# A change to a kernel

A Trainium2 kernel in raw Bass. Each change is traced through the code before it is run; then its result is given, and at the end why.

## The inputs

From the reference program:

~~~python
D_MODEL = 1024
BATCH = 1
SEQ = 256
DEPTH = 1
DEC_BATCH = 8
DEC_SEQ = 8
PAST_LEN = 1024
PAGE_SIZE = 128
GLA_HEADS = 4
GLA_DK = D_MODEL // 2 // GLA_HEADS
GLA_DV = D_MODEL // GLA_HEADS
GLA_LOWRANK = 16
GLA_GATE_NORM = 16.0
GLA_CHUNK = 16
MOBA_HEADS = 8
MOBA_HD = 64
MOBA_BLOCK = 256
MOBA_TOPK = 3
MOBA_QCHUNK = 16
ROPE_THETA = 10000.0
N_EXPERTS = 32
TOP_K = 4
D_FF = D_MODEL
SWIGLU_LIMIT = 7.0
SWIGLU_ALPHA = 1.702
MOE_BLOCK = 128
EPS = 1e-6
GLA_KW = GLA_HEADS * GLA_DK
GLA_VW = GLA_HEADS * GLA_DV
MOBA_W = MOBA_HEADS * MOBA_HD
IN_SPLITS = (GLA_KW, GLA_KW, GLA_VW, GLA_VW, GLA_LOWRANK, MOBA_W, MOBA_W, MOBA_W, D_MODEL, D_MODEL)
IN_WIDTH = 2 * GLA_KW + 2 * GLA_VW + GLA_LOWRANK + 3 * MOBA_W + 2 * D_MODEL
kernel_name = 'hybrid_gla_moba_moe_decode_step'
_drawn_inputs = setup_inputs
def setup_inputs(seed: int = 0) -> dict:
    key = jax.random.key(seed)
    ks = jax.random.split(key, 32)
    n_pages = PAST_LEN // PAGE_SIZE
    n_used = DEC_BATCH * n_pages
    n_pool = n_used + (n_used + 3) // 4
    def nrm(k, shape, scale):
        return jax.random.normal(k, shape, jnp.float32) * scale
    D = D_MODEL
    return {
        'x_prompt': nrm(ks[0], (BATCH, SEQ, D), 1.0),
        'x_sample': nrm(ks[1], (DEC_BATCH, DEC_SEQ, D), 1.0),
        'cache_k': nrm(ks[2], (DEPTH, n_pool, PAGE_SIZE, MOBA_HEADS, MOBA_HD), 1.0),
        'cache_v': nrm(ks[3], (DEPTH, n_pool, PAGE_SIZE, MOBA_HEADS, MOBA_HD), 1.0),
        'state_gla': nrm(ks[4], (DEPTH, DEC_BATCH, GLA_HEADS, GLA_DK, GLA_DV), 1.0),
        'page_table': jax.random.permutation(ks[5], n_pool)[:n_used].reshape(DEC_BATCH, n_pages).astype(jnp.int32),
        'c_prompt': nrm(ks[6], (BATCH, D), 1.0),
        'c_sample': nrm(ks[7], (DEC_BATCH, D), 1.0),
        'w_ada': nrm(ks[8], (DEPTH, D, 6 * D), D ** -0.5),
        'b_ada': nrm(ks[9], (DEPTH, 6 * D), 0.01),
        'g_norm1': 1.0 + nrm(ks[10], (DEPTH, D), 0.02),
        'w_in': nrm(ks[11], (DEPTH, D, IN_WIDTH), D ** -0.5),
        'w_gla_a2': nrm(ks[12], (DEPTH, GLA_LOWRANK, GLA_KW), GLA_LOWRANK ** -0.5),
        'b_gla_a2': nrm(ks[13], (DEPTH, GLA_KW), 0.1),
        'g_gla_head': 1.0 + nrm(ks[14], (DEPTH, GLA_DV), 0.02),
        'w_proj_gla': nrm(ks[15], (DEPTH, GLA_VW, D), GLA_VW ** -0.5),
        'w_proj_moba': nrm(ks[16], (DEPTH, MOBA_W, D), MOBA_W ** -0.5),
        'w_out': nrm(ks[17], (DEPTH, D, D), D ** -0.5),
        'g_norm2': 1.0 + nrm(ks[18], (DEPTH, D), 0.02),
        'w_router': nrm(ks[19], (DEPTH, D, N_EXPERTS), D ** -0.5),
        'b_router': nrm(ks[20], (DEPTH, N_EXPERTS), 0.01),
        'w_gate_up': nrm(ks[21], (DEPTH, N_EXPERTS, D, 2 * D_FF), D ** -0.5),
        'b_gate_up': nrm(ks[22], (DEPTH, N_EXPERTS, 2 * D_FF), 0.01),
        'w_down': nrm(ks[23], (DEPTH, N_EXPERTS, D_FF, D), D_FF ** -0.5),
        'b_down': nrm(ks[24], (DEPTH, N_EXPERTS, D), 0.01),
        'g_final': 1.0 + nrm(ks[25], (D,), 0.02),
    }
def setup_inputs(seed=0):
    import zlib
    import numpy as np
    out = dict(_drawn_inputs(seed))
    spreads = {}
    factors = {'g_norm1': 2.721,
     'g_gla_head': 3.607,
     'b_gate_up': 38.225,
     'b_down': 55.177,
     'g_final': 7.639,
     'g_norm2': 3.526,
     'b_router': 6.247}
    for name, (base, spread) in spreads.items():
        noise = np.random.default_rng([zlib.crc32(name.encode()), seed]).standard_normal(out[name].shape)
        drawn = base * np.exp(spread * noise) if base else spread * noise
        out[name] = __import__('jax').numpy.asarray(drawn.astype(out[name].dtype))
    for name, factor in factors.items():
        out[name] = (out[name] * factor).astype(out[name].dtype)
    return out
~~~

## The kernel

This version passes the check below. Parts that the changes do not touch are left out, as marked.

~~~python
from contextlib import ExitStack
import concourse.bass as bass
from concourse import mybir
F32 = mybir.dt.float32
I32 = mybir.dt.int32
U32 = mybir.dt.uint32
ACT = mybir.ActivationFunctionType
ALU = mybir.AluOpType
AX = mybir.AxisListType.X
P = 128
D = 1024
KD = D // P
NP_TOK, NB, LS = 256, 8, 8
NS_TOK = NB * LS
T = NP_TOK + NS_TOK
TILES = ((0, 128), (128, 128), (256, 64))
GH, DK, DV = 4, 128, 256
# ... lines 18 to 23 stand in the diff
PAGE, NPAGES = 128, 8
BLOCK = 256
NBLK = PAGE * NPAGES // BLOCK
NEG = -1e30
GATE_NORM = 16.0
LEVELS = (16, 32, 64)
CLAMP = 38.0 * GATE_NORM
EPS = 1e-6
NE, TOPK = 32, 4
BT = 64
NX = 19
NCOL = 52
FREE = 1024
LIMIT, ALPHA = 7.0, 1.702
C_GQ, C_GK, C_GV, C_GR, C_GA = 0, 512, 1024, 2048, 3072
C_MQ, C_MK, C_MV, C_BA, C_BB = 3088, 3600, 4112, 4624, 5648
# ... lines 40 to 53 left out
def constants():
# ... lines 55 to 70 left out
    half = HD // 2
# ... lines 72 to 92 left out
        self.engine, self.sem, self.fixed, self.local, self.loop, self.per = engine, sem, 0, 0, None, 0
# ... lines 94 to 103 left out
def decoder_layer(nc, x_prompt, x_sample, cache_k, cache_v, state_gla, page_table, c_prompt, c_sample,
# ... lines 105 to 107 left out
    with ExitStack() as ctx:
# ... lines 109 to 138 left out
        oTm = part(mem, o + 9472, PAIRS, T)
# ... lines 140 to 143 left out
        mqT = part(mem, o + 13312, PAIRS, T)
        mkT = part(mem, o + 14592, PAIRS, T)
        mv_tok = part(mem, o + 15872, 3, MH * HD)
# ... lines 147 to 153 left out
        raw = part(mem, g0 + 3072, MH * HD)
# ... lines 155 to 157 left out
        rot = part(mem, g0, 2, 3, MH * HD)
# ... lines 159 to 161 left out
        om_tok = part(mem, g0 + 2304, 2, MH * HD)
        kTs = part(mem, g0, PAIRS, PAGE * NPAGES)
# ... lines 164 to 166 left out
        qs = part(mem, g0 + 6336, PAIRS, 32)
# ... lines 168 to 267 left out
        ps = ctx.enter_context(nc.psum_tensor("ps", [P, 8, 512], F32))
# ... lines 269 to 278 left out
        fm_ps, fm_sb, gr_sb, tm_ps, tm_sb = (sem(n) for n in ("fm_ps", "fm_sb", "gr_sb", "tm_ps", "tm_sb"))
        gla_d, gla_a, q128_sb = sem("gla_d"), sem("gla_a"), sem("q128_sb")
        kt_ps, kt_sb, km_sb, qm_sb, att_ps, att_sb, d_ps, s_new, o_part = (
            sem(n) for n in ("kt_ps", "kt_sb", "km_sb", "qm_sb", "att_ps", "att_sb", "d_ps", "s_new", "o_part"))
        o_sq, o_inv, o_norm, ot_ps, ot_sb, s_first = (sem(n) for n in ("o_sq", "o_inv", "o_norm", "ot_ps", "ot_sb", "s_first"))
        ms_ps, ms_max, ms_exp, mt_ps, mt_sb, mo_ps, mo_sb, mot_ps, mot_sb = (
            sem(n) for n in ("ms_ps", "ms_max", "ms_exp", "mt_ps", "mt_sb", "mo_ps", "mo_sb", "mot_ps", "mot_sb"))
# ... lines 286 to 312 left out
        for c, c0 in enumerate((C_GV, C_GV + 512, C_MQ, C_MK, C_MV)):
            w2d[N_TM[c]] = (w_in2, c0)
        for c in range(2):
            w2d[N_GR[c]], w2d[N_BA + c], w2d[N_BA + 2 + c] = (w_in2, C_GR + 512 * c), (w_in2, C_BA + 512 * c), (w_in2, C_BB + 512 * c)
        for n, w, c0 in ((N_PROJ, w_proj_gla, 512), (N_PROJ + 2, w_out, 0), (N_PROJ + 3, w_out, 512)):
            w2d[n] = (w[0], c0)
# ... lines 319 to 351 left out
        def _(sp):
# ... lines 353 to 357 left out
            def load(n):
                if n >= PRE:
                    sp.wait_ge(*used[n - PRE])
                if n in w2d:
                    w, c0 = w2d[n]
                    sp.dma_start(item(n), w[:, c0:c0 + 512].rearrange("(k p) n -> p k n", p=P)).then_inc(land[n % PRE], 16)
# ... lines 364 to 472 left out
        def _(pe):
# ... lines 474 to 492 left out
            def ada(g, q):
                if q == 0 and g:
                    pe.wait_ge(mod_done, g)
                elif q == 0:
                    pe.wait_ge(cT_sb, 1)
                wait_item(pe, N_ADA[g][q])
                w = ring[:, N_ADA[g][q] % PRE, :].rearrange("p (k n) -> p k n", k=2)
                for k in range(2):
                    for j in range(4):
                        last = mm(ps[32 * j:32 * j + 32, 3 if g == 2 else 6, :], scT[:, 2 * q + k, :], w[:, k, 512 * j:512 * j + 512],
                                  start=q == 0 and k == 0, stop=q == 3 and k == 1)
                last.then_inc(ada_ps, 1)
# ... lines 505 to 509 left out
            for q in range(4):
                ada(0, q)
            ada_rows(0)
            def fm_free(n):
                if n >= 3:
                    pe.wait_ge(fm_sb, n - 2)
# ... lines 516 to 534 left out
            pe.wait_ge(fm_sb, 1)
# ... lines 536 to 538 left out
            for c in range(5):
# ... lines 540 to 545 left out
                            last = mm(ps[0:n, 3 + t, :], hT[:, k, t0:t0 + n], item(N_TM[c])[:, k, :], start=k == 0, stop=k == KD - 1)
                            continue
                        for f in range(2):
                            last = mm(ps[64 * f:64 * f + 64, 5, 0:256], hT[:, k, t0:t0 + n], item(N_TM[c])[:, k, 256 * f:256 * f + 256],
                                      start=k == 0, stop=k == KD - 1)
                    last.then_inc(tm_ps, 1)
                    if c == 4 and t == 0:
                        ada_rows(1)
                if c < 4:
                    ada(1, c)
            fm_item(13, N_GR[0])
            fm_item(17, N_GR[1])
            pe.wait_ge(tm_sb, 12)
            for j in range(8):
                which, p = divmod(j, 4)
                fm_free(21 + j)
# ... lines 562 to 568 stand in the diff
                t, h = divmod(u, GH)
                cols = slice(t * P, (t + 1) * P)
                if u == 1:
                    pe.wait_ge(kt_sb, 1)
                elif u > 1:
                    pe.wait_ge(att_sb, u if u >= GH else u - 1)
                for j, (kk, qq) in enumerate(((ekT, eqT), (elT, e0T), (k32, q32), (k64, q64))):
                    last = mm(ps[:, SCORE_BANKS[u], j * P:(j + 1) * P], kk[:, h, cols], qq[:, h, cols], start=True, stop=True)
                last.then_inc(att_ps, 1)
            def o_and_delta(u):
                t, h = divmod(u, GH)
                values = v_tok[:, t, h * DV:(h + 1) * DV]
                pe.wait_ge(att_sb, u + 1)
                if u >= 2:
                    pe.wait_ge(o_norm, u - 1)
                if t:
# ... lines 585 to 588 left out
                pe.wait_ge(kt_sb, 3)
                if u >= 2:
                    pe.wait_ge(s_first, min(u - 1, GH))
                if u > GH + 1:
                    pe.wait_ge(s_new, u - 1 - GH)
                mm(ps[:, u % 2, 0:DV], k_tok[:, t, h * DK:(h + 1) * DK], values, start=True, stop=True).then_inc(d_ps, 1)
            def o_transposes(t):
                n = TILES[t][1]
                pe.wait_ge(o_norm, GH * (t + 1))
                if t:
                    pe.wait_ge(ot_sb, t)
                for m in range(KD):
                    to = ps[:, 7 if m < 4 else 2, (m % 4) * n:(m % 4 + 1) * n]
                    if t < 2:
                        last = tr(to, o_tok[:, m * P:(m + 1) * P])
                    else:
# ... lines 605 to 610 stand in the diff
                        last = tr(ps[:, (2, 7)[t], h * DK:(h + 1) * DK], k128[:, h, t0:t0 + n])
# ... lines 612 to 623 stand in the diff
            def sample_scores(h):
                n, s0 = NS_TOK, slice(NP_TOK, T)
                pe.wait_ge(att_sb, 2 * GH + h)
                mm(ps[0:n, 4, 0:n], ekT[:, h, s0], eqT[:, h, s0], start=True, stop=True).then_inc(att_ps, 1)
            def sample_out(h):
                u = 2 * GH + h
                pe.wait_ge(att_sb, u + 1)
                pe.wait_ge(qm_sb, h + 1)
                pe.wait_ge(o_norm, u - 1)
                for j in range(4):
                    mm(ps[32 * j:32 * j + 32, 5 + u % 2, 0:DV], att_s[:, u % 2, 32 * j:32 * j + 32], v_tok[:, 2, h * DV:(h + 1) * DV],
                       start=True, stop=False)
                for a in range(2):
                    for j in range(4):
                        c = 2 * j + a
                        prior = ring[:, (N_S0 + c // 4) % PRE, ((c % 4) * GH + h) * DV:((c % 4) * GH + h + 1) * DV]
                        last = mm(ps[32 * j:32 * j + 32, 5 + u % 2, 0:DV], qm[:, h % 2, c, :], prior, start=False, stop=a == 1)
                last.then_inc(o_part, 1)
            def sample_deltas(h, a):
                pe.wait_ge(km_sb, h + 1)
                for i in range(4 * a, 4 * a + 4):
                    rows = slice(32 * (i % 4), 32 * (i % 4) + 32)
                    pe.wait_ge(s_new, max(GH, GH + 8 * h + i - 3))
                    if h == 0 and i == 2:
                        pe.wait_ge(ot_sb, 2)
                    mm(ps[:, DELTA_BANKS[i % 4], 0:DV], km[rows, h % 2, a, :], v_tok[rows, 2, h * DV:(h + 1) * DV],
                       start=True, stop=True).then_inc(d_ps, 1)
            def gate_steps(n, bank, k0, k1):
                it, m = N_BA + (n - 29) // 4, (n - 29) % 4
                if k0 == 0:
                    wait_item(pe, it)
                    pe.wait_ge(fm_sb, n if bank == 3 else n - 1)
                    if n == 42:
                        pe.wait_ge(ms_max, MH)
                for k in range(k0, k1):
                    last = mm(ps[:, bank, 0:T], item(it)[:, k, m * P:(m + 1) * P], hT[:, k, :], start=k == 0, stop=k == KD - 1)
                if k1 == KD:
                    last.then_inc(fm_ps, 1)
            sample_scores(0)
            wait_item(pe, N_S0)
            wait_item(pe, N_S0 + 1)
            sample_out(0)
            ada_rows(2)
            o_transposes(1)
            pe.wait_ge(mod_done, 3)
# ... lines 669 to 689 stand in the diff
                    pe.wait_ge(mt_sb, h - 1)
                for j in range(3):
                    last = tr(ps[:, 4 + h % 2, j * P:(j + 1) * P], pexp[:, h % 2, j * P:(j + 1) * P])
                last.then_inc(mt_ps, 1)
            def prompt_values(h):
                pe.wait_ge(mt_sb, h + 1)
                if h >= 2:
                    pe.wait_ge(mo_sb, h - 1)
                bank, hs = 6 + h % 2, slice(h * HD, (h + 1) * HD)
                mm(ps[:, bank, 0:HD], ptp[:, h % 2, 0:P], mv_tok[:, 0, hs], start=True, stop=True)
# ... lines 700 to 723 stand in the diff
                for t in range(2):
                    last = tr(ps[:, 4 + p // 2, (p % 2) * 256 + t * P:(p % 2) * 256 + (t + 1) * P], om_tok[:, t, p * P:(p + 1) * P])
            last.then_inc(mot_ps, 1)
            gate_steps(42, gate_bank(42), 4, KD)
            def probs_copied(n):
                pe.wait_ge(cp_a, n)
                pe.wait_ge(cp_d, n)
            TURN_STEPS = ((0, 0, 8), (1, 0, 8), (2, 0, 4), (2, 4, 8), (3, 0, 4), (3, 4, 8))
            def cache_keys(b, half, par, j0=0, j1=2 * PAIRS):
                nk = N_CACHE + 2 * par
                pe.wait_ge(land[nk % PRE], half * (16 * NPAGES) + landed[nk])
                for jj in range(j0, j1):
                    p, f = divmod(jj, 2)
                    if jj >= 3:
                        pe.wait_ge(kt2_sb, b * 8 + jj - 2)
                    for q in range(4):
                        last = tr(ps[:, jj % 3, q * P:(q + 1) * P], item(nk)[:, 4 * f + q, p * P:(p + 1) * P])
                    last.then_inc(kt2_ps, 1)
            def cache_scores(b):
                pe.wait_ge(kt2_sb, b * 8 + 8)
                pe.wait_ge(q_sb, b + 1)
                for f in range(2):
                    for p in range(PAIRS):
                        mm(ps[32 * p:32 * p + 32, 4 + f, :], qs[:, p, :], kTs[:, p, 512 * f:512 * f + 512], start=True, stop=True)
                for p in range(PAIRS):
                    last = mm(ps[32 * p:32 * p + 32, 6, 0:NS_TOK], qs[:, p, :], mkT[:, p, NP_TOK:T], start=True, stop=True)
# ... lines 750 to 757 left out
            def cache_values(b, half, par):
                nv = N_CACHE + 2 * par + 1
                pe.wait_ge(v_land[par], (half + 1) * (16 * NPAGES))
                for j in range(NPAGES + 1):
                    for p in range(PAIRS):
                        if j < NPAGES:
                            last = mm(ps[32 * p:32 * p + 32, 7, 0:P], pts[:, j, 32 * p:32 * p + 32], item(nv)[:, j, p * P:(p + 1) * P],
                                      start=j == 0, stop=False)
                        else:
                            last = mm(ps[32 * p:32 * p + 32, 7, 0:P], pto[:, 32 * p:32 * p + 32],
                                      mv_tok[:, 2, p * P:(p + 1) * P], start=False, stop=True)
                last.then_inc(co_ps, 1)
            def cache_out(b):
                pe.wait_ge(co_sb, b + 1)
                tr(ps[:, 7, 0:P], osm).then_inc(cot_ps, 1)
            def turn_steps(n, k0, k1):
                if k0 == 0:
# ... lines 775 to 780 stand in the diff
                    last.then_inc(pj_ps, 1)
            def project(n):
                which, m = divmod(n, KD)
                it = N_PROJ + (0 if which == 0 else 1 if which == 1 else 2 + m // 4)
                wait_item(pe, it)
                pe.wait_ge(pj_sb, n - 3)
                kc = PAIRS if which == 1 else KD
                w = ring[:, it % PRE, :].rearrange("p (k n) -> p k n", k=kc)
                src = (oTg, oTm, hT)[which]
                bank = ps[:, n % 4, 0:T]
                c0 = m * P if which == 1 else (m % 4) * P
                for k in range(kc):
                    if n == 16:
                        pe.wait_ge(pj_sb, 9 + k)
                    last = mm(bank, w[:, k, c0:c0 + P], src[:, k, :], start=k == 0, stop=k == kc - 1)
                last.then_inc(pj_ps, 1)
            pe.sem_inc(cot_sb, 1)
            pe.wait_ge(fm_sb, 42)
            cache_keys(0, 0, 0, 0, 4)
            gate_steps(43, gate_bank(43), 0, 4)
            cache_keys(0, 0, 0, 4, 8)
            gate_steps(43, gate_bank(43), 4, KD)
            pe.wait_ge(mot_sb, 2)
            cache_scores(0)
# ... lines 805 to 811 stand in the diff
                cache_keys(b + 1, half + par, 1 - par)
                pe.wait_ge(cot_sb, b)
                cache_values(b - 1, half + par - 1, 1 - par)
                turn_steps(*TURN_STEPS[b - 1])
                cache_probs(b, b * 8 + 16)
                cache_out(b - 1)
            for b in range(1, NB - 1):
                cache_turn(b, b // 2, b % 2)
            cache_scores(NB - 1)
            probs_copied(NB - 1)
            for n in range(4, 7):
                project(n)
            pe.wait_ge(cot_sb, NB - 1)
            cache_values(NB - 2, NB // 2 - 1, 0)
            pe.wait_ge(pj_sb, 7)
            cache_probs(NB - 1, NB * 8)
# ... lines 828 to 850 left out
            def x_rows(t, f, bank):
                t0, n = TILES[t]
                for q in range(4):
                    last = tr(ps[0:n, bank, q * P:(q + 1) * P], xT[:, 4 * f + q, t0:t0 + n])
# ... lines 855 to 886 left out
            for tt in range(3):
                nn, cols = TILES[tt][1], slice(NE * (tt + 1), 4 * NE)
# ... lines 889 to 904 left out
                    last.then_inc(h2t_ps, 1)
            pe.wait_ge(gate_x_sb, 1)
            for f in range(2):
                for q in range(4):
                    last = mm(ps[0:NS_TOK, 6 + f, q * P:(q + 1) * P], gate_x[:, 4 * f + q, :], ident, start=True, stop=True)
                last.then_inc(row_ps, 1)
            def gather(par, n):
                pe.wait_ge(hot_sb, n + 1)
                for t, (_, rows) in enumerate(TILES):
                    for f in range(2):
                        last = mm(ps[64 * f:64 * f + 64, 0, :], hot[par][0:rows, t, :], h2_tok[0:rows, t, 512 * f:512 * f + 512],
                                  start=t == 0, stop=t == 2)
                last.then_inc(xg_ps, 1)
            def tokens_t(n):
                pe.wait_ge(xg_sb, n + 1)
                for j in range(4):
# ... lines 921 to 928 stand in the diff
            def gate_up(n, weights):
                pe.wait_ge(xe_sb, n + 1)
                for s in range(PRE):
                    pe.wait_ge(land[s], weights + land0[s])
                    w = ring[:, s, :].rearrange("p (k n) -> p k n", k=2)
                    for k in range(2):
                        for q in range(4):
                            out = ps[64 * (q % 2):64 * (q % 2) + 64, 2 + q // 2, :]
                            last = mm(out, xeT[:, 2 * (s % 2) + k, s // 2, :], w[:, k, 512 * q:512 * q + 512], start=False, stop=s == 3 and k == 1)
                    last.then_inc(slot_used, 1)
            def act_t(n):
                pe.wait_ge(act_sb, n + 1)
                for c in range(4):
                    last = tr(ps[:, 1, c * P:(c + 1) * P], act_m[:, c:c + 4 * P - 3:4])
                last.then_inc(at_ps, 1)
            def down(n, weights, copied):
# ... lines 945 to 954 left out
            def combine(par, t, bank, done, y=None):
                t0, n = TILES[t]
                y = y_out[par] if y is None else y
                for f in range(2):
                    rows = slice(64 * f, 64 * f + 64)
                    last = mm(ps[0:n, bank + f, :], spread[par][rows, t0:t0 + n], y[rows, :], start=True, stop=True)
                last.then_inc(done, 1)
            def expert(par, n):
                pe.wait_ge(y_sb, n)
                gather(1 - par, n + 1)
                pe.wait_ge(spread_sb, n)
                pe.wait_ge(gated_sb, n * 3 - 1)
                combine(1 - par, 0, 4 + 2 * ((1 - par) % 2), comb_ps)
                act_t(n)
                pe.wait_ge(gated_sb, n * 3)
                combine(1 - par, 1, 4 + 2 * ((2 - par) % 2), comb_ps)
                down(n, (n + 1) * 16, n + 2)
                tokens_t(n + 1)
                pe.wait_ge(gated_sb, n * 3 + 1)
                pe.sem_inc(turns, 1)
                combine(1 - par, 2, 4 + 2 * ((3 - par) % 2), comb_ps)
                gate_up_bias(1 - par)
                gate_up(n + 1, (n + 2) * 16)
# ... lines 978 to 985 stand in the diff
            pe.wait_ge(pair_sb, 1)
            for j in range(3 * TOPK):
                nn = TILES[j // TOPK][1]
                last = mm(ps[0:BT, 7, 0:2 * NCOL], row_oh[0:nn, j, :], pair_oh[0:nn, :, j, :], start=j == 0, stop=j == 3 * TOPK - 1)
            last.then_inc(slots_ps, 1)
            for t, (t0, n) in enumerate(TILES):
                last = tr(ps[:, 6, t0:t0 + n], g_all[0:n, t, :], n)
            last.then_inc(gall_ps, 1)
            pe.wait_ge(slots_sb, 1)
            combine(1, 0, 6, comb_ps)
            act_t(0)
            combine(1, 1, 4, comb_ps)
            down(0, 16, 2)
            tokens_t(1)
            pe.wait_ge(gated_sb, 1)
            combine(1, 2, 6, comb_ps)
            gate_up_bias(1)
# ... lines 1003 to 1021 left out
            with pe.If(n_extra > 0):
                with pe.Fori(0, NX) as i:
                    with pe.If(i < n_extra):
# ... lines 1025 to 1028 left out
                        gate_up_bias(0)
# ... lines 1030 to 1051 left out
        def _(act):
# ... lines 1053 to 1068 left out
            for n in range(13):
                act.wait_ge(fm_ps, n + 1)
                bank = ps[:, n % 3, 0:T]
                if n == 0:
                    a.copy(gaT[0:16, :], bank[0:16, :]).then_inc(fm_sb, 1)
                elif n < 5:
                    a.copy(gqT[:, n - 1, :], bank).then_inc(fm_sb, 1)
                elif n < 9:
                    a.copy(gkT[:, n - 5, :], bank).then_inc(fm_sb, 1)
                else:
                    h = n - 9
                    a.activation(elT[:, h, :], bank, ACT.Identity, bias=vT[:, V_BA2 + h:V_BA2 + h + 1]).then_inc(fm_sb, 1)
            act.wait_ge(gla_d, 1)
            a.activation(eqT, eqT, ACT.Exp).then_inc(act_step, 1)
            act.wait_ge(act_step, 1)
            a.activation(eqT, eqT, ACT.Ln, bias=1.0).then_inc(gla_a, 1)
            act.wait_ge(gla_d, 3)
            a.activation(ekT, eqT, ACT.Exp, scale=-1.0 / GATE_NORM).then_inc(act_step, 1)
            act.wait_ge(act_step, 2)
            a.activation(eqT, eqT, ACT.Exp, scale=1.0 / GATE_NORM).then_inc(act_step, 1)
            a.activation(e0T, bT, ACT.Exp, scale=1.0 / GATE_NORM).then_inc(gla_a, 1)
            act.wait_ge(gla_d, 4)
            a.activation(elT, elT, ACT.Exp, scale=1.0 / GATE_NORM).then_inc(gla_a, 1)
            for n in range(13, 21):
                act.wait_ge(fm_ps, n + 1)
                a.activation(grT[:, n - 13, :], ps[:, n % 3, 0:T], ACT.Sigmoid).then_inc(fm_sb, 1)
            for n in range(21, 29):
                act.wait_ge(fm_ps, n + 1)
                which, p = divmod(n - 21, 4)
# ... lines 1098 to 1104 stand in the diff
            def gate(n):
                act.wait_ge(fm_ps, n + 1)
                m = n - 29
                a.activation((ba_m + bb_m)[m], ps[:, 3 if m < 4 or n >= 42 else n % 2, 0:T], ACT.Sigmoid).then_inc(fm_sb, 1)
            def head_squares(u):
                act.wait_ge(o_part, u + 1)
                a.activation(tmp[:, 0:DV], ps[:, 5 + u % 2, 0:DV], ACT.Square, accum_out=colA[:, u % 2:u % 2 + 1]).then_inc(act_step, 1)
                act.wait_ge(act_step, 4 + u)
                a.activation(colC[:, u % 2:u % 2 + 1], colA[:, u % 2:u % 2 + 1], ACT.Sqrt, scale=1.0 / DV, bias=eps).then_inc(o_sq, 1)
            def head_normed(u):
                t, h = divmod(u, GH)
                act.wait_ge(o_inv, u + 1)
                if t and h == 0:
                    act.wait_ge(ot_ps, t)
                a.activation(o_tok[:, h * DV:(h + 1) * DV], ps[:, 5 + u % 2, 0:DV], ACT.Identity, scale=colB[:, u % 2:u % 2 + 1]).then_inc(o_norm, 1)
            for t in range(3):
                for h in range(GH):
                    u = GH * t + h
                    if 0 < u < 2 * GH:
                        head_normed(u - 1)
                    head_squares(u)
# ... lines 1126 to 1132 stand in the diff
                        head_normed(u)
                    if t == 2:
                        gate(29 + h)
            def probs_t(h):
                act.wait_ge(mt_ps, h + 1)
# ... lines 1138 to 1144 stand in the diff
                    act.wait_ge(mo_sb, h - 1)
                e = pexp[:, h % 2, :]
                x = pin[:, h % 2, :]
                for t, (c0, c1) in enumerate(((0, P), (P, 3 * P))):
# ... lines 1149 to 1158 stand in the diff
                a.copy(oTm[:, 2 * f:2 * f + 2, 0:NP_TOK], ps[:, 4 + f, :].rearrange("p (a b) -> p a b", b=NP_TOK)).then_inc(mot_sb, 1)
            def cache_keys(b):
                for jj in range(8):
                    act.wait_ge(kt2_ps, b * 8 + jj + 1)
                    f = jj % 2
                    a.copy(kTs[:, jj // 2, 512 * f:512 * f + 512], ps[:, jj % 3, :]).then_inc(kt2_sb, 1)
            def cache_exp(b):
                act.wait_ge(cs_max, b + 1)
                for j in range(NBLK + 1):
                    c0, c1 = (BLOCK * j, BLOCK * (j + 1)) if j < NBLK else (PAGE * NPAGES, PAGE * NPAGES + NS_TOK)
                    src = ps[:, 4 + j // 2, (j % 2) * BLOCK:(j % 2 + 1) * BLOCK] if j < NBLK else tmp[:, 0:NS_TOK]
                    last = a.activation(pex[:, c0:c1], src, ACT.Exp, scale=HD ** -0.5, bias=colB[:, j:j + 1], accum_out=colC[:, j:j + 1])
                last.then_inc(cs_exp, 1)
                act.wait_ge(cp_ps, b + 1)
                a.copy(pts[:, 0:4, :], ps[:, 0, :].rearrange("p (a b) -> p a b", b=P))
                a.copy(pto[0:NS_TOK, :], ps[0:NS_TOK, 2, 0:P]).then_inc(cp_a, 1)
            gate(42)
            cache_keys(0)
            gate(43)
            cache_keys(1)
            cache_exp(0)
            gate(44)
# ... lines 1181 to 1191 left out
            def x_rows(i, t, f, bank):
                n = TILES[t][1]
                row_copied(i, x_res[0:n, t, 512 * f:512 * f + 512], ps[0:n, bank, :])
# ... lines 1195 to 1238 left out
            for f in range(2):
                rows = slice(64 * f, 64 * f + 64)
                last = a.copy(gate_y[rows, :], gate_p[rows, 512 * f:512 * f + 512])
# ... lines 1242 to 1269 left out
        def _(dve):
# ... lines 1271 to 1340 left out
            def decay(step):
                if step == 0:
                    dve.wait_ge(fm_sb, 13)
# ... lines 1344 to 1382 left out
            for n in range(15):
                c, t = divmod(n, 3)
                rows = TILES[t][1]
                dve.wait_ge(tm_ps, n + 1)
                bank = ps[0:rows, 3 + t, :]
                if t == 2:
                    to = v_tok[0:rows, 2, 512 * c:512 * c + 512] if c < 2 else raw[0:rows, :] if c < 4 else mv_tok[0:rows, 2, :]
# ... lines 1390 to 1393 left out
                    if c in (2, 3):
                        link(last)
                        bank = raw[0:rows, :]
                    else:
                        last.then_inc(tm_sb, 1)
                elif c < 2:
                    v.tensor_copy(v_tok[0:rows, t, 512 * c:512 * c + 512], bank).then_inc(tm_sb, 1)
                elif c == 4:
                    v.tensor_copy(mv_tok[0:rows, t, :], bank).then_inc(tm_sb, 1)
                if 2 <= c < 4:
                    x = bank.rearrange("p (h a d) -> p h a d", a=2, d=HD // 2)
                    r = rot[0:rows, c - 2, t, :].rearrange("p (h a d) -> p h a d", a=2, d=HD // 2)
                    cos = const("cos")[0:rows, None, 32 * t:32 * t + 32].to_broadcast([rows, MH, 32])
                    sin = const("sin")[0:rows, None, 32 * t:32 * t + 32].to_broadcast([rows, MH, 32])
                    s = tmp[0:rows, 0:256].rearrange("p (h d) -> p h d", d=32)
# ... lines 1409 to 1419 left out
            for m in range(8):
                dve.wait_ge(fm_sb, 14 + m)
                v.tensor_tensor(grT[:, m, :], ps[:, (13 + m) % 3, 0:T], grT[:, m, :], ALU.mult).then_inc(gr_sb, 1)
            dve.wait_ge(fm_sb, 29)
# ... lines 1424 to 1435 left out
                dve.wait_ge(s_first, h + 1)
                dve.wait_ge(o_part, u + 1)
                v.scalar_tensor_tensor(state[:, h, :], state[:, h, :], e128[:, h, t:t + 1], ps[:, u % 2, 0:DV], ALU.mult, ALU.add).then_inc(s_new, 1)
            def inverse(u):
                dve.wait_ge(o_sq, u + 1)
                if u >= 2:
                    dve.wait_ge(o_norm, u - 1)
                v.reciprocal(colB[:, u % 2:u % 2 + 1], colC[:, u % 2:u % 2 + 1]).then_inc(o_inv, 1)
            def gated(t):
                t0, n = TILES[t]
                dve.wait_ge(ot_ps, t + 1)
                for f in range(2):
                    for j in range(2):
                        src = ps[:, 2 if f else 7, 0:4 * n].rearrange("p (h j n) -> p j h n", j=2, n=n)[:, j]
                        gr = grT[:, 4 * f:4 * f + 4, t0:t0 + n].rearrange("p (h j) n -> p j h n", j=2)[:, j]
                        to = oTg[:, 4 * f:4 * f + 4, t0:t0 + n].rearrange("p (h j) n -> p j h n", j=2)[:, j]
# ... lines 1452 to 1458 stand in the diff
                if h >= 2:
                    dve.wait_ge(o_part, 2 * GH + h - 1)
                    dve.wait_ge(d_ps, 2 * GH + 8 * (h - 1))
                else:
                    dve.wait_ge(att_ps, 2 * GH)
                    dve.wait_ge(kt_sb, 1)
                q = e0T[:, h, NP_TOK:T].rearrange("p (j a l) -> p j a l", a=2, l=LS)
                for a in range(2):
                    to = qm[:, h % 2].rearrange("p (j a) n -> p j a n", a=2)[:, :, a, LS * a:LS * a + LS]
                    last = v.tensor_copy(to, q[:, :, a, :])
                last.then_inc(qm_sb, 1)
                v.tensor_tensor(km[:, h % 2], ks_tok[h][:, None, :].to_broadcast([P, 2, DK]),
                                const("rows_s")[:, :, None].to_broadcast([P, 2, DK]), ALU.mult).then_inc(km_sb, 1)
            def sample_masked(h):
                n, u = NS_TOK, 2 * GH + h
                if h >= 2:
# ... lines 1475 to 1498 left out
                for i, c in enumerate(DELTAS):
                    if i == 4:
                        if h + 1 < GH:
                            sample_masks(h + 1)
                        inverse(u)
                    dve.wait_ge(d_ps, 2 * GH + 8 * h + i + 1)
                    dve.wait_ge(o_part, u + 1)
                    s0 = ring[:, (N_S0 + c // 4) % PRE, ((c % 4) * GH + h) * DV:((c % 4) * GH + h + 1) * DV]
                    v.scalar_tensor_tensor(s0, s0, edec[:, h, 16 + c:17 + c], ps[:, DELTA_BANKS[i % 4], 0:DV], ALU.mult, ALU.add).then_inc(s_new, 1)
            gated(2)
            dve.wait_ge(gs_out, 16)
            def prompt_out(h):
                dve.wait_ge(mo_ps, h + 1)
                link(v.reciprocal(colD[:, 2 * (h % 2):2 * (h % 2) + 2], colC[:, 2 * (h % 2):2 * (h % 2) + 2]))
                for t in range(2):
                    last = v.tensor_scalar(om_tok[:, t, h * HD:(h + 1) * HD], ps[:, 6 + h % 2, t * HD:(t + 1) * HD],
# ... lines 1515 to 1523 stand in the diff
                if h == 0:
                    dve.wait_ge(cst2_in, 16)
                link(v.tensor_tensor(x, ps[:, 2 + h % 2, 0:384], const("causal"), ALU.add))
                v.tensor_reduce(colA[:, 0:1], x[:, 0:P], AX, ALU.max)
                link(v.tensor_reduce(colA[:, 1:2], x[:, P:3 * P], AX, ALU.max))
                v.tensor_scalar(colB[:, 2 * (h % 2):2 * (h % 2) + 2], colA[:, 0:2], -HD ** -0.5, None, ALU.mult).then_inc(ms_max, 1)
            prompt_out(MH - 2)
            prompt_out(MH - 1)
            dve.wait_ge(mot_sb, 2)
            v.memset(pto[NS_TOK:P, :], 0.0)
            link(v.memset(qs, 0.0))
            def queries(b):
                for hh in range(2):
                    rows = slice(64 * hh, 64 * hh + 64)
                    last = v.tensor_copy(qs[rows, :, 8 * hh:8 * hh + 8], mqT[rows, :, bass.ds(b * LS + NP_TOK, LS)])
                last.then_inc(q_sb, 1)
            def cache_max(b):
# ... lines 1541 to 1560 left out
                link(v.tensor_scalar(colB[:, 4:5], colD[:, 5:6], -HD ** -0.5, None, ALU.mult))
# ... lines 1562 to 1571 left out
            def cache_out(b):
                dve.wait_ge(cot_ps, b + 1)
                for hh in range(2):
                    rows = slice(64 * hh, 64 * hh + 64)
                    src = ps[rows, 7, 0:P].rearrange("p (a r) -> p a r", r=32)[:, :, 8 * hh:8 * hh + 8]
                    last = v.tensor_copy(oTm[rows, :, bass.ds(b * LS + NP_TOK, LS)], src)
                last.then_inc(cot_sb, 1)
            def projected(n):
                which, m = divmod(n, KD)
                dve.wait_ge(pj_ps, n + 1)
                bank = ps[:, 3, 0:T] if n < 4 else ps[:, n % 4, 0:T]
                if which == 0:
                    v.tensor_tensor(ba_m[m], bank, ba_m[m], ALU.mult).then_inc(pj_sb, 1)
                elif which == 1:
                    link(v.tensor_tensor(bbT[:, m, :], bank, bbT[:, m, :], ALU.mult))
                    v.tensor_tensor(hT[:, m, :], ba_m[m], bbT[:, m, :], ALU.add).then_inc(pj_sb, 1)
                else:
                    v.scalar_tensor_tensor(xT[:, m, 0:NP_TOK], bank[:, 0:NP_TOK], modT[:, 2, m, 0:1], xT[:, m, 0:NP_TOK], ALU.mult, ALU.add)
                    w = tmp[:, 0:NS_TOK].rearrange("p (b l) -> p b l", l=LS)
                    link(v.tensor_tensor(w, bank[:, NP_TOK:T].rearrange("p (b l) -> p b l", l=LS),
# ... lines 1592 to 1668 left out
            def token_slots(par, n):
                for t, (_, rows) in enumerate(TILES):
                    v.tensor_scalar(hot[par][0:rows, t, :], const("iota")[0:rows, :], 1.0, slot1[0:rows, t, bass.ds(n, 1)], ALU.add, ALU.is_equal)
# ... lines 1672 to 1710 left out
            for t0, t1, n in ((0, 2, P), (2, 3, NS_TOK)):
                js = slice(TOPK * t0, TOPK * t1)
# ... lines 1713 to 1745 left out
            def summed(t, bank):
                n = TILES[t][1]
                g = (gate_s if t == 2 else gate_p)[0:n, :]
                return (v.tensor_tensor(y_gated[0:n, :].rearrange("p (f d) -> p f d", f=2), ps[0:n, bank:bank + 2, :],
                                        g.rearrange("p (f d) -> p f d", f=2), ALU.mult),
                        lambda: v.tensor_tensor(x_res[0:n, t, :], x_res[0:n, t, :], y_gated[0:n, :], ALU.add))
            def add_rows(t, bank, tiles):
                dve.wait_ge(comb_ps, tiles + 1)
                dve.wait_ge(sum_sb, tiles)
                first, second = summed(t, bank)
# ... lines 1756 to 1761 left out
            for half in range(2):
                rows = slice(BT * half, BT * half + BT)
                v.tensor_scalar(tok_f[rows, :], ps[0:BT, 7, 0:NCOL], float(FREE), None, ALU.add)
                v.tensor_copy(gate_sl[rows, :], ps[0:BT, 7, NCOL:2 * NCOL])
# ... lines 1766 to 1878 left out
~~~

## The check

Each version is built for the chip and then run in the instruction-level simulator with its race detector on. The run must end, and the outputs must be finite and agree with the reference within bounds. A version can fail by a data race, a semaphore race, a deadlock, NaN or inf, wrong values, a read of memory that it has not written, or a refusal by the build. The simulator fills memory that was never written with NaN and refuses most reads of bytes that still belong to an earlier tile.

## Change 1, to the kernel above

~~~diff
--- before.py
+++ after.py
@@ -18,6 +18,7 @@
 CH = 16
 DELTAS = [4 * (j % 2) + 2 * (j // 2) + i for i in range(2) for j in range(4)]
 DELTA_BANKS = (0, 1, 2, 7)
+ADA_UNITS = (2, 4, 5, 6)
 SCORE_BANKS = (4, 2, 4, 2, 4, 4, 4, 4)
 MH, HD = 8, 64
 PAIRS = MH // 2
@@ -562,7 +563,6 @@
                 for t, (t0, n) in enumerate(TILES):
                     last = tr(ps[:, (21 + j) % 3, t0:t0 + n], rot[0:n, which, t, p * P:(p + 1) * P], n)
                 last.then_inc(fm_ps, 1)
-            pe.wait_ge(fm_sb, 29)
             pe.wait_ge(gla_d, 5)
             pe.wait_ge(tm_sb, 15)
             def att_scores(u):
@@ -605,6 +605,7 @@
                         last = mm(to, o_tok[:, m * P:(m + 1) * P], ident.rearrange("p (q i) -> p q i", i=32)[:, :, 0:16], start=True, stop=True)
                 last.then_inc(ot_ps, 1)
             att_scores(0)
+            pe.wait_ge(fm_sb, 29)
             for t, (t0, n) in enumerate(TILES):
                 for h in range(GH):
                     if t < 2:
@@ -612,12 +613,12 @@
                     else:
                         for f in range(2):
                             last = mm(ps[64 * f:64 * f + 64, 3, h * DK:(h + 1) * DK], elT[:, h, t0:t0 + n], ident, start=True, stop=True)
-            last.then_inc(kt_ps, 1)
+                last.then_inc(kt_ps, 1)
             for u in range(2 * GH):
                 if u + 1 < 2 * GH:
                     att_scores(u + 1)
-                if u >= GH:
-                    ada(2, u - GH)
+                if u in ADA_UNITS:
+                    ada(2, ADA_UNITS.index(u))
                 o_and_delta(u)
                 if u == GH:
                     o_transposes(0)
@@ -669,21 +670,25 @@
             for h in range(GH):
                 if h + 1 < GH:
                     sample_scores(h + 1)
-                sample_deltas(h, 0)
+                if h:
+                    sample_deltas(h, 0)
                 gate_steps(29 + h, 3, 0, 4)
-                sample_deltas(h, 1)
+                sample_deltas(h, 1 if h else 0)
                 gate_steps(29 + h, 3, 4, 8)
+                if h == 0:
+                    sample_deltas(h, 1)
                 if h + 1 < GH:
                     sample_out(h + 1)
             def gate_bank(n):
                 return n % 2 if n < 42 else 3
-            def prompt_scores(h):
-                p, q0 = h // 2, HD * (h % 2)
-                if h >= 2:
-                    pe.wait_ge(ms_max, h - 1)
-                bank = 2 + h % 2
-                mm(ps[:, bank, 0:128], mqT[q0:q0 + HD, p, 0:128], mkT[q0:q0 + HD, p, 0:128], start=True, stop=True)
-                mm(ps[:, bank, 128:384], mqT[q0:q0 + HD, p, 128:256], mkT[q0:q0 + HD, p, 0:256], start=True, stop=True).then_inc(ms_ps, 1)
+            def prompt_scores(p):
+                if p:
+                    pe.wait_ge(ms_max, 2 * p)
+                for c0, c1, n in ((0, 128, 128), (128, 256, 256)):
+                    for hh in range(2):
+                        rows = slice(HD * hh, HD * hh + HD)
+                        last = mm(ps[:, 2 + hh, c0:c0 + n], mqT[rows, p, c0:c1], mkT[rows, p, 0:n], start=True, stop=True)
+                last.then_inc(ms_ps, 1)
             def prompt_probs(h):
                 pe.wait_ge(ms_exp, h + 1)
                 if h >= 2:
@@ -700,24 +705,27 @@
                 mm(ps[:, bank, HD:2 * HD], ptp[:, h % 2, P:2 * P], mv_tok[:, 0, hs], start=True, stop=False)
                 mm(ps[:, bank, HD:2 * HD], ptp[:, h % 2, 2 * P:3 * P], mv_tok[:, 1, hs], start=False, stop=True).then_inc(mo_ps, 1)
             pe.wait_ge(s_new, 9 * GH)
-            for h in range(MH):
-                n = 33 + h
-                gate_steps(n, gate_bank(n), 0, 3)
-                if h == 0:
+            for p in range(PAIRS):
+                n = 33 + 2 * p
+                gate_steps(n, gate_bank(n), 0, 4)
+                if p == 0:
                     o_transposes(2)
-                    gate_steps(n, gate_bank(n), 3, 6)
+                    gate_steps(n, gate_bank(n), 4, 6)
                     pe.wait_ge(ot_sb, 3)
-                if h >= 2:
-                    prompt_values(h - 2)
-                prompt_scores(h)
-                gate_steps(n, gate_bank(n), 3 if h else 6, KD)
-                if h:
-                    prompt_probs(h - 1)
+                else:
+                    prompt_values(2 * p - 2)
+                    gate_steps(n, gate_bank(n), 4, 6)
+                    prompt_values(2 * p - 1)
+                prompt_scores(p)
+                gate_steps(n, gate_bank(n), 6, KD)
+                gate_steps(n + 1, gate_bank(n + 1), 0, 6)
+                prompt_probs(2 * p)
+                gate_steps(n + 1, gate_bank(n + 1), 6, KD)
+                prompt_probs(2 * p + 1)
+            gate_steps(41, gate_bank(41), 0, 4)
             prompt_values(MH - 2)
-            gate_steps(41, gate_bank(41), 0, 4)
-            prompt_probs(MH - 1)
+            prompt_values(MH - 1)
             gate_steps(41, gate_bank(41), 4, KD)
-            prompt_values(MH - 1)
             gate_steps(42, gate_bank(42), 0, 4)
             pe.wait_ge(mo_sb, MH)
             for p in range(PAIRS):
@@ -775,6 +783,8 @@
                     pe.wait_ge(aux_in, 16)
                     if n:
                         pe.wait_ge(pj_sb, n)
+                    else:
+                        pe.wait_ge(fm_sb, 45)
                 for k in range(k0, k1):
                     last = mm(ps[:, 3, 0:T], aux[:, k, n * P:n * P + P], oTg[:, k, :], start=k == 0, stop=k == KD - 1)
                 if k1 == KD:
@@ -805,7 +815,6 @@
             cache_keys(1, 0, 1)
             gate_steps(44, gate_bank(44), 0, KD)
             cache_probs(0, 16)
-            pe.wait_ge(fm_sb, 45)
             def cache_turn(b, half, par):
                 cache_scores(b)
                 probs_copied(b)
@@ -921,8 +930,8 @@
                     c0 = 2 * P * (j // 2) + j % 2
                     last = tr(ps[:, 1, j * P:(j + 1) * P], x_in[:, c0:c0 + 2 * P - 1:2])
                 last.then_inc(xe_ps, 1)
-            def gate_up_bias(par):
-                for q in range(4):
+            def gate_up_bias(par, quarters=range(4)):
+                for q in quarters:
                     rows = slice(32 * (q // 2), 32 * (q // 2) + 32)
                     mm(ps[64 * (q % 2):64 * (q % 2) + 64, 2 + q // 2, :], sel_e[rows, par:par + 1].to_broadcast([32, BT]),
                        b_gu[rows, 512 * (q % 2):512 * (q % 2) + 512], start=True, stop=False)
@@ -978,8 +987,9 @@
             pe.wait_ge(bias_in, 64)
             pe.wait_ge(h2t_sb, 6)
             gather(0, 0)
-            gate_up_bias(0)
+            gate_up_bias(0, (0, 1))
             tokens_t(0)
+            gate_up_bias(0, (2, 3))
             gate_up(0, 16)
             gather(1, 1)
             pe.wait_ge(row_sb, 10)
@@ -1098,7 +1108,9 @@
                 a.copy((mqT, mkT)[which][:, p, :], ps[:, n % 3, 0:T]).then_inc(fm_sb, 1)
             act.wait_ge(kt_ps, 1)
             a.copy(k_tok[:, 0, :], ps[:, 2, :]).then_inc(kt_sb, 1)
+            act.wait_ge(kt_ps, 2)
             a.copy(k_tok[:, 1, :], ps[:, 7, :]).then_inc(kt_sb, 1)
+            act.wait_ge(kt_ps, 3)
             for h in range(0, GH, 2):
                 last = a.copy(late[:, 7168 - 640 * h:7168 - 640 * h + 2 * DK], ps[:, 3, h * DK:(h + 2) * DK])
             last.then_inc(kt_sb, 1)
@@ -1126,7 +1138,7 @@
                     if t == 0:
                         act.wait_ge(d_ps, u + 1)
                         a.copy(state[:, h, :], ps[:, u % 2, 0:DV]).then_inc(s_first, 1)
-                    if u == 2 * GH - 1:
+                    if u == ADA_UNITS[-1] + 1:
                         act.wait_ge(ada_ps, 12)
                         a.copy(mod_sb, ps[:, 3, :]).then_inc(mod_rows, 1)
                     if u >= 2 * GH - 1:
@@ -1138,7 +1150,7 @@
                 if h >= 2:
                     act.wait_ge(mo_ps, h - 1)
                 a.copy(ptp[:, h % 2, :], ps[:, 4 + h % 2, 0:384]).then_inc(mt_sb, 1)
-            for h in range(MH):
+            def prompt_exp(h):
                 act.wait_ge(ms_max, h + 1)
                 if h >= 2:
                     act.wait_ge(mt_ps, h - 1)
@@ -1149,10 +1161,13 @@
                     last = a.activation(e[:, c0:c1], x[:, c0:c1], ACT.Exp, scale=HD ** -0.5, bias=colB[:, 2 * (h % 2) + t:2 * (h % 2) + t + 1],
                                         accum_out=colC[:, 2 * (h % 2) + t:2 * (h % 2) + t + 1])
                 last.then_inc(ms_exp, 1)
-                gate(33 + h)
-                if h:
-                    probs_t(h - 1)
-            probs_t(MH - 1)
+            for p in range(PAIRS):
+                gate(33 + 2 * p)
+                prompt_exp(2 * p)
+                prompt_exp(2 * p + 1)
+                probs_t(2 * p)
+                gate(34 + 2 * p)
+                probs_t(2 * p + 1)
             gate(41)
             act.wait_ge(mot_ps, 1)
             for f in range(2):
@@ -1452,7 +1467,7 @@
                         last = v.scalar_tensor_tensor(to, src, vT[:, V_GH + j:V_GH + j + 1], gr, ALU.mult, ALU.mult)
                 last.then_inc(ot_sb, 1)
             masked(0)
-            dve.wait_ge(kt_ps, 1)
+            dve.wait_ge(kt_ps, 3)
             v.memset(qm, 0.0)
             link(v.memset(att_s, 0.0))
             def sample_masks(h):
@@ -1515,9 +1530,10 @@
                                            colD[:, 2 * (h % 2) + t:2 * (h % 2) + t + 1], None, ALU.mult)
                 last.then_inc(mo_sb, 1)
             for h in range(MH):
-                if h >= 2:
+                if h >= 2 and h % 2 == 0:
                     prompt_out(h - 2)
-                dve.wait_ge(ms_ps, h + 1)
+                    prompt_out(h - 1)
+                dve.wait_ge(ms_ps, h // 2 + 1)
                 if h >= 2:
                     dve.wait_ge(ms_exp, h - 1)
                 x = pin[:, h % 2, :]
~~~

### Trace

1. Hunks in order.
- `ADA_UNITS = (2, 4, 5, 6)`: names the units before which `ada(2, q)` runs (bank 3, sem `ada_ps`).
- `pe.wait_ge(fm_sb, 29)` moves from before `att_scores(0)` (bank 4) to after it, before the k transposes (banks 2, 7, 3).
- `kt_ps` now counts one per tile, 3 in all. ACT waits 1, 2, 3; DVE waits 3.
- `sample_deltas(0, 0)` and `(0, 1)` each come half a gate later (banks 0, 1, 2, 7 against gate bank 3).
- `prompt_scores` takes a pair: banks 2 and 3, with `ms_ps` one per pair. The gate, values and probs order is new on PE, ACT and DVE.
- `fm_sb` 45 moves into the first `turn_steps` (bank 3).
- `gate_up_bias` is split in halves round `tokens_t(0)` (banks 2, 3 against 1).
- The copy of `mod_sb` is at `u == ADA_UNITS[-1] + 1`.

2. `ada(2, 0)` now stands before `o_and_delta(2)`. Is bank 3 free? The last user is the sample k transpose, which ACT copies with the third `kt_sb`. `o_and_delta(0)` contains `pe.wait_ge(kt_sb, 3)`, so PE has passed it. Index: u=2,4,5,6 gives q=0,1,2,3. ACT copies at u=7 after `act.wait_ge(ada_ps, 12)`, with 4+4+4 = 12. `mod_done` 2 is raised in lines left out; ring items are loaded in order. Nothing printed makes either depend on u=2 or later.

3. `att_scores(0)` without `fm_sb` 29. It writes bank 4 (`SCORE_BANKS[0]`). Items 21 to 28 use banks `n % 3`, so 0 to 2. Bank 4 was last a token bank (3 + t with t=1), covered by `tm_sb` 15. Its operands rest on `gla_d` 5, still waited. The first k transpose writes bank 2, used by item 26, and `fm_sb` 29 stands before it. Bank use closes.

4. `kt_ps` per tile. ACT at 1 reads bank 2 while PE writes 7; at 2 it reads 7 while PE writes 3; at 3 it reads 3. No shared bank. `att_scores(1)` writes bank 2 after `kt_sb` 1, the copy of bank 2. Does an early write of `k_tok` hit something PE still transposes (`k128`, `elT`)? The placements of `k_tok` and `k128` are left out, so this stays open without a guess. DVE's memsets of `qm` and `att_s` wait for 3, the former meaning. `sample_masks` reads `ks_tok` after `att_ps` 8, and PE issued that score after passing `kt_sb` 3.

5. Deltas of head 0. PE: gate 29 k 0-3, deltas i=0..3, gate 29 k 4-7 with `fm_ps` 30, deltas i=4..7, `sample_out(1)`. Gate 29 waits for `fm_sb` 29 and its item, nothing from the deltas. Delta i=4 waits for `s_new` 5, which DVE gives after `d_ps` 9 and `o_part` 9; both are issued earlier. DVE's `inverse(8)` needs only i=0..3 behind it, ACT then norms unit 8 and takes gate 29. No cycle. Bank 7 at i=3 is behind `ot_sb` 2, waited at i=2.

6. `prompt_scores(0)`. It writes `ps[:, 2 + hh, ...]`, so bank 2 and, new at this point, bank 3. Row tile 0 always goes to bank 2 and row tile 64 to bank 3, so two row tiles never share a bank. Who held bank 3 before? `gate_steps(29 + h, 3, ...)` for h=0..3; the last is item 32. ACT reads it in `gate(32)`: m=3, `3 if m < 4`, bank 3, and increments `fm_sb` to 33.

7. Does PE wait for `fm_sb` 33 before that write? Waits after gate 32 are:
- `pe.wait_ge(s_new, 9 * GH)`: 36, from DVE's state updates.
- `gate_steps(33, 1, 0, 4)`: `pe.wait_ge(fm_sb, n if bank == 3 else n - 1)` with bank 1 gives 32, which is reached by `gate(31)`.
- `o_transposes(2)`: `o_norm` 12 and `ot_sb` 2.
- `gate_steps(33, 1, 4, 6)`: k0 is not 0, no wait.
- `pe.wait_ge(ot_sb, 3)`: from DVE's `gated(2)`, which waits for `ot_ps` 3 only.
- `prompt_scores(0)`: `if p:` is false, no wait.
None is 33.

8. Can one of them imply `gate(32)` indirectly? ACT at u=11 runs `head_squares(11)`, `head_normed(11)`, then `gate(32)`. `o_norm` 12 is set by `head_normed(11)`, before the gate activation. `s_new` 36 needs `o_part` 12 and deltas, not the gate. `ot_sb` 3 follows from `ot_ps` 3, hence `o_norm` 12. The item wait for `N_BA + 1` hangs on the item four back, which precedes `N_BA` itself and so cannot need the end of gate 32. So nothing printed orders ACT's read of bank 3 with PE's hh=1 write.

9. In the old order bank 3 was first written by `prompt_scores(1)`, after `gate_steps(34, ..., 0, 3)`, whose wait is n - 1 = 33. The new order puts `gate_steps(34, ..., 0, 6)` after `prompt_scores(0)`, so that wait comes too late. The Trainium skill's PSUM page calls for a guard by bank and quadrant; both accesses cover all partitions of bank 3 and columns 0 to 319 overlap outright. In time ACT is usually through long before, since PE does two gate pieces and eight transposes between; the order is missing all the same.

10. Remaining pair loop. p=1: `ms_max` 2 covers banks 2 and 3. `prompt_values(0)` and `(1)` need `mt_sb` 1 and 2; ACT's `probs_t(1)` follows `gate(34)`, whose `fm_ps` 35 PE signals before `prompt_probs(1)`. DVE at h=2 does `prompt_out(0)` and `(1)` on `mo_ps` 2, then `ms_ps` 2. `colC` is rewritten by `prompt_exp(2)` only after `ms_max` 3, behind both outs. Last trip: `prompt_values(6)` and `(7)` need `mt_sb` 7 and 8 and `mo_sb` 5 and 6, all given at h=6 or earlier on DVE. `ms_ps` ends at 4, as `7 // 2 + 1`. No deadlock.

11. `fm_sb` 45: before the first `turn_steps` PE writes banks 0-2, 4-7, not 3; the wait stands before the bank 3 matmuls. Bias split: quarters 0, 1 go to bank 2 and 2, 3 to bank 3, each before `gate_up`; `tokens_t(0)` is in bank 1. Both close.

12. Weighing: one fault is found, the unordered pair on bank 3 between ACT's `gate(32)` and PE's first head-1 score matmul. It needs no special schedule to be unordered, and values would probably come out right, so the race detector is expected to meet it first. The open aliasing of `k_tok` would fall in the same class. Forecast: a data race.

Verdict before the run: it fails with a data race (chance of passing: 8 in 100).

### Result

The version failed with a data race.

~~~text
PsumBankConflict: PSUM bank conflict (core 0): PE WRITE(ps) and the earlier Activation READ(ps) both use PSUM bank 3, partitions 0-31, and nothing orders them: the earlier instruction is Activation instruction #102 and engine PE is only synchronized with Activation instructions through #101.
Prior Instruction I-4200 : ACT Activation wait:S[fm_ps]>=33 out=[dt.float32@ring_set+23808:[[24576, 128], [1, 320]]] in=[dt.float32@ps_set+1536:[[4096, 128], [1, 320]], 0, 1, 0] func=ActivationFunctionType.Sigmoid  update:S[fm_sb]++1
Current Instruction I-1827 :  PE Matmult out=[dt.float32@ps_set+1536:[[4096, 128], [1, 128]]] in=[dt.float32@mem_set+1824960:[[28248, 64], [1, 128]], dt.float32@mem_set+1823680:[[28248, 64], [1, 128]]] start_tensor_calc=True stop_tensor_calc=True tile_size=(64, 128) tile_position=(64, 0) 
~~~

## Trying a fix

Steps 6 to 9 found this. The Activation READ, waiting for `fm_ps` 33, is `gate(32)`; the PE WRITE at `tile_position=(64, 0)` is `prompt_scores(0)` with `hh` 1. The repair must make PE wait for `fm_sb` 33 before bank 3 is rewritten.

~~~diff
--- before.py
+++ after.py
@@ -685,4 +685,6 @@
                 if p:
                     pe.wait_ge(ms_max, 2 * p)
+                else:
+                    pe.wait_ge(fm_sb, 33)
                 for c0, c1, n in ((0, 128, 128), (128, 256, 256)):
                     for hh in range(2):
~~~

`gate(32)` raises `fm_sb` to 33 on completion, so its read of bank 3 now precedes both score matmuls. Its input, `fm_ps` 33, was signalled by PE earlier, and ACT reaches it before `gate(33)`, so no deadlock follows. Later pairs already wait for `ms_max`. The remaining risk is a second fault hidden behind this one, above all the left-out placement of `k_tok` against `k128` and `elT`, or a left-out ring wait. Chance of passing: 83 in 100.

The patched version passed the check.

The run confirms that the added wait closes the reported conflict, in the simulator and not on a chip. The patch cures the fault with the reader's own count. It stands ahead of all of pair 0's score matmuls, so the bank 2 ones are held as well. The pairing of heads stays. The feared `k_tok` aliasing did not show.

## Why change 1 failed

The Trainium skill's PSUM page decides it: accesses by two engines are guarded by bank and quadrant. Before the change `prompt_scores(1)` wrote bank 3 first, and the wait for 33 in `gate_steps(34, ...)`, which stands before matmuls into bank 0, protected the gate's read. Now `prompt_scores(0)` writes bank 3 ahead of that wait. A chip does not arbitrate: accesses by two engines that meet in time in one bank and quadrant raise an error and the reads mostly come out wrong, and an early write would spoil the gate.

The trace in hindsight. The forecast was right, and steps 6 to 9 decided it. Step 10 is false in "all given at h=6 or earlier on DVE": `mo_sb` 5 and 6 are DVE's, but `mt_sb` 7 and 8 come from ACT's `probs_t(6)` and `probs_t(7)`. Step 2 rested on the left-out `mod_done`, and step 11 partly on the lines left out after the last printed matmul of `cache_scores`. Step 4 left the placement of `k_tok` open; the patched version has the same `kt_ps` split, so the simulator found no fault there.

To carry over. When a change moves a write of a PSUM bank earlier, find the last access of each other engine to the same bank and quadrants, and check that a wait still orders that access before the new first write, directly or through another engine. A wait that stands before a write to another bank may have been the only guard.
